# A change to a kernel

A Trainium2 kernel in raw Bass. Each change is traced through the code before it is run; then its result is given, and at the end why.

## The inputs

From the reference program:

~~~python
D_MODEL = 2048
BATCH = 1
SEQ = 256
DEPTH = 1
ATTN_WIDTH = D_MODEL // 2
HEAD_DIM = 64
N_Q_HEADS = ATTN_WIDTH // HEAD_DIM
N_KV_HEADS = 2
GROUP = N_Q_HEADS // N_KV_HEADS
KV_WIDTH = N_KV_HEADS * HEAD_DIM
WINDOW = 128
BLOCK = 128
RNN_WIDTH = D_MODEL - ATTN_WIDTH
RNN_HEAD_DIM = 128
N_RNN_HEADS = RNN_WIDTH // RNN_HEAD_DIM
CHUNK = 64
MIX_WIDTH = ATTN_WIDTH + RNN_WIDTH
D_FF = 4 * D_MODEL
IN_WIDTH = ATTN_WIDTH + 2 * KV_WIDTH + 4 * RNN_WIDTH
SPLITS = tuple(int(s) for s in np.cumsum([ATTN_WIDTH, KV_WIDTH, KV_WIDTH,
                                           RNN_WIDTH, RNN_WIDTH, RNN_WIDTH]))
EPS = 1e-6
DEPTH_2 = 2
MIX = D_MODEL
D_MLA = MIX // 2
D_CONV = MIX - D_MLA
N_HEADS = 8
NOPE_DIM = 128
ROPE_DIM = 64
V_DIM = D_MLA // N_HEADS
QK_DIM = NOPE_DIM + ROPE_DIM
Q_LORA = 512
KV_LORA = 256
ROPE_THETA = 10000.0
Q_BLOCK = 128
CONV_K = 31
IN_COLS = Q_LORA + KV_LORA + ROPE_DIM + D_MLA + 2 * D_CONV + D_CONV
_drawn_inputs = setup_inputs
def setup_inputs(seed=0):
    out = dict(first_inputs(seed))
    for name, value in second_inputs(seed + 1).items():
        if name != "x":
            out[name + "_2"] = value
    return out
def setup_inputs(seed=0):
    import zlib
    import numpy as np
    out = dict(_drawn_inputs(seed))
    spreads = {}
    factors = {'rnn_lb_logits': 8.0,
     'ada_b_2': 4.919,
     'norm_g_2': 3.803,
     'q_lat_g_2': 8.0,
     'kv_lat_g_2': 8.0,
     'q_norm_g_2': 8.0,
     'k_norm_g_2': 8.0,
     'glu_b_2': 8.0,
     'dw_b_2': 8.0,
     'conv_ln_g_2': 5.493,
     'conv_ln_b_2': 8.0,
     'b_pw_2': 8.0}
    for name, (base, spread) in spreads.items():
        noise = np.random.default_rng([zlib.crc32(name.encode()), seed]).standard_normal(out[name].shape)
        drawn = base * np.exp(spread * noise) if base else spread * noise
        out[name] = __import__('jax').numpy.asarray(drawn.astype(out[name].dtype))
    for name, factor in factors.items():
        out[name] = (out[name] * factor).astype(out[name].dtype)
    return out
~~~

## The kernel

This version passes the check below. Parts that the changes do not touch are left out, as marked.

~~~python
from contextlib import ExitStack
import numpy as np
import concourse.bass as bass
from concourse import mybir
F32 = mybir.dt.float32
F32R = mybir.dt.float32r
U32 = mybir.dt.uint32
I32 = mybir.dt.int32
ACT = mybir.ActivationFunctionType
ALU = mybir.AluOpType
AX = mybir.AxisListType
EPS = 1e-6
# ... lines 13 to 15 left out
NHL = 4
LAG = 4
# ... lines 18 to 20 left out
def columns():
# ... lines 22 to 65 left out
        tt = np.array([b * 2 * m + m + i for b in range(64 // m) for i in range(m)])[None, :]
# ... lines 67 to 89 left out
        self.e, self.signals, self.passed = e, signals, {}
    def wait_ge(self, name, value):
        if self.passed.get(name, 0) < value:
            self.passed[name] = value
            self.e.wait_ge(self.signals[name], value)
def step(nk):
    return max(2, nk // 2)
class Course:
# ... lines 98 to 108 left out
    def start(self, strand):
        self.strands.append(strand)
        return strand
# ... lines 112 to 129 left out
    def begin(self, n):
        for j in range(n.first, n.first + n.count):
            _, _, nk, w, _ = self.halves[j]
# ... lines 133 to 153 left out
        self.first, self.count, self.k0, self.kts, self.width = first, count, k0, kts, width
        self.pair, self.taken, self.before, self.done = pair, taken, before, first + count
        self.staggered, self.onto = staggered, onto
def weight_course(t):
# ... lines 158 to 164 left out
    def weights(tensor, which, k0=0, k1=None, pair=None):
        nonlocal turn
        kts, widths = sizes[tensor]
        for g in which:
# ... lines 169 to 171 left out
            for k in range(k0, k1 or kts, 8 if tensor == "w_up" else 4):
                nk = 8 if tensor == "w_up" else min(4, kts - k)
# ... lines 174 to 212 left out
    group, first, stored, taken, before = {}, 0, 0, 0, {}
    for tensor, g, k0, k1, kts, w, pair in order:
        count = (k1 - k0) // (4 if tensor == "w_up" else 2)
        mark = None
        if k1 == kts:
# ... lines 218 to 221 left out
                mark = ("g_mul", 8 * int(tensor[7]) + 2 * g + 2)
# ... lines 223 to 226 left out
            elif tensor == "w_down" and g in (4, 5):
                mark = ("y_sum", 2 * g - 6)
            elif tensor == "w_down" and g >= 6:
                mark = ("y_gain", 2 * g + 2)
            elif tensor == "w_up":
# ... lines 232 to 235 left out
        staggered = (tensor, g) in (("w_out", 3), ("w_down", 7)) or (tensor[:6] == "w_out2" and g == 3)
        n = Group(first, count, k0, kts, w, pair, mark, None if k0 else before.get(pair), staggered,
                  tensor == "w_down" and g >= 6)
        before[pair] = mark
        group[(tensor, g) if k1 == kts else (tensor, g, "half")] = n
        first += count
    return chunks, group
# ... lines 243 to 249 stand in the diff
    "rope_v rope_t up_low up_sum up_relu up_sq up_h up_l "
    "gc uz taps0 taps1 l_sq l_ss l_rms l_root l_mul l_h l_l "
    "q_rope_sq h_sq h_sum h_rope_sum h_ms h_root h_gain h_rot h_sin h_rope h_wide h_apply "
    "a_score a_in a_top a_exp a_add a_probs a_tp a_pt a_pv a_out o_h o_l "
    "n_sum n_part n_mean n_sub n_sq n_ss n_ms n_root n_scale n_silu p_h p_l pw g_mm g_col g_out g_row g_mul x2"
).split()
def tiles(nc, ctx):
    ncol, nconst = columns()[1], constant_places()[1]
# ... lines 258 to 260 left out
    sb(ctx, "X", [128, 2, 2048])
# ... lines 262 to 269 left out
    sb(ctx, "PK", [128, ncol])
    sb(ctx, "CN", [128, nconst])
    sb(ctx, "Y", [128, 2, 2048])
# ... lines 273 to 279 left out
    for i in range(8):
        m[f"PS{i}"] = ctx.enter_context(nc.psum_tensor(f"PS{i}", [128, 512], F32))
# ... lines 282 to 284 left out
        sb(c, "FR", [128, 8, 256])
# ... lines 286 to 288 left out
        sb(c, "VA", [128, 2, 128])
        sb(c, "SINK", [128, 16])
        sb(c, "S", [128, 8, 384])
# ... lines 292 to 294 left out
        sb(c, "LB", [128, 2, 8])
# ... lines 296 to 324 left out
                sb(f, "GT", [128, 2048])
# ... lines 326 to 342 left out
def views(m):
    col, place = columns()[0], constant_places()[0]
    def pk(name):
# ... lines 346 to 356 left out
PAIRS = (0, 4, 1, 5, 2, 6, 3, 7)
TURNED_BY = ((2, 4, 6, 8), (3, 4, 6, 8), (3, 4, 6, 8), (3, 4, 6, 8))
V4 = "p (h c t) -> p h c t"
def tensor_program(e, m, signals, plan):
    chunks, group = plan
    pe = Queue(e, signals)
    pk, cn = views(m)
    ident, ones = cn("ident"), cn("ones")
    bank = [m[f"PS{i}"] for i in range(8)]
    free = {}
    HTh, HTl, Y, VT = m["HTh"], m["HTl"], m["Y"], m["VT"]
# ... lines 368 to 371 left out
    course = Course(chunks, split, adaptive)
    def small():
        b = course.small_bank()
        if b in free:
            pe.wait_ge(*free[b])
        return b
    def mm(b, c0, c1, lhs, rhs, st, sp, rows=slice(0, 128)):
        return e.matmul(bank[b][rows, c0:c1], lhs, rhs, start=st, stop=sp, skip_group_check=True)
    def row_products(bk, cols, rows, tt, ah, al, wh, wl, at, first, final):
# ... lines 381 to 402 stand in the diff
            pe.wait_ge("split", j + 1)
            for kk in range(nk):
                pe.wait_ge(*ready(2 * (j - n.first) + kk))
            op = tile(j, nk, 0)
# ... lines 407 to 412 stand in the diff
            free[2 * n.pair] = free[2 * n.pair + 1] = n.taken
    def products(n, act_h, act_l, ready, cols=None, rows=None, early=None):
        if n.before:
            pe.wait_ge(*n.before)
        if n.pair >= 2 and n.k0 == 0 and not n.onto:
            for b in (2 * n.pair, 2 * n.pair + 1):
                pe.wait_ge(*free[b])
        bk = [bank[2 * n.pair], bank[2 * n.pair + 1]]
        kt = n.k0
        for j, nk in course.begin(n):
            wh, wl, w = m[f"WH{j % NHL}"], m[f"WL{j % NHL}"], n.width
            pe.wait_ge("split", j + 1)
            for kk in range(nk):
                first, final = kt == 0 and not n.onto, kt == n.kts - 1
                ah, al = act_h(kt), act_l(kt)
                if early and j == n.first:
# ... lines 429 to 434 left out
                    pe.wait_ge(*ready(kt))
# ... lines 436 to 441 left out
                pe.wait_ge(*ready(kt))
# ... lines 443 to 455 left out
    def spread_sum(b, of, ready=None):
        for i in range(8):
            if ready:
                pe.wait_ge(*ready(i))
# ... lines 460 to 462 left out
    def joint_products(n, ready, turning):
        if n.before:
            pe.wait_ge(*n.before)
        bk = [bank[2 * n.pair], bank[2 * n.pair + 1]]
        kt = 0
        for j, nk in course.begin(n):
            wh, wl = m[f"WH{j % NHL}"], m[f"WL{j % NHL}"]
            pe.wait_ge("split", j + 1)
            for kk in range(nk):
                if turning and j == n.first and kk == 2:
                    course.beat()
                pe.wait_ge(*ready(kt))
# ... lines 475 to 482 left out
    def keep_warm(n):
        b = 4 + (course.turn + 1) % 4
        pe.wait_ge(*free[b])
# ... lines 486 to 490 left out
    def turn(q):
        for kt in range(16):
            b = small()
            pe.wait_ge("id", 16)
            pe.wait_ge("xs", 8 * q + TURNED_BY[q][kt // 4])
            for tt in range(2):
                op = e.transpose(bank[b][:, 128 * tt:128 * tt + 128], Y[:, tt, 128 * kt:128 * kt + 128], ident)
            op.then_inc(signals["turned"], 1)
            free[b] = ("ht_l", 16 * q + kt + 1) if q < 2 else ("ht_v", 16 * (q - 2) + kt + 1)
            if kt % (4 if q == 1 else 2) == (3 if q == 1 else 1):
                yield
    def h_ready(q):
        return lambda kt: ("ht_l", 16 * q + kt + 1)
    def h_early(q):
        return lambda kt: ("ht_h", 16 + kt + 1) if q < 2 else ("ht_v", 16 * (q - 2) + kt + 1)
    flags = set()
    def attention():
        QA, KA, VA, S = m["QA"], m["KA"], m["VA"], m["S"]
        PT = Y[:, 0, 0:1536].rearrange("p (a b) -> p a b", a=4)
# ... lines 510 to 516 stand in the diff
                        pair.append(small())
                    pe.wait_ge(*group["w_in", 2].taken)
                    pe.wait_ge(*group["w_in", g].taken)
                    for lo, b in zip((0, 64), pair):
                        mm(b, 0, 128, QA[lo:lo + 64, j, 0:128], KA[lo:lo + 64, 0:128], True, False)
                    for k, (lo, b) in enumerate(zip((0, 64), pair)):
                        mm(b, 128, 384, QA[lo:lo + 64, j, 128:256], KA[lo:lo + 64, :], False, True).then_inc(
                            signals["score"], 1)
                        free[b] = ("score_in", 8 * g + n + k + 1)
                if n == 9 and g == 0:
                    b = small()
                    for v in range(2):
# ... lines 529 to 552 stand in the diff
        pe.wait_ge("cn", 16)
        pe.wait_ge("att_sq", 1)
        spread_sum(b, lambda i: S[:, i, 0:256]).then_inc(signals["att_ss"], 1)
        free[b] = ("att_part", 1)
# ... lines 557 to 560 left out
        mm(b, 0, 256, ones, m["MXB"][:, :], True, True).then_inc(signals["att_ss"], 1)
        free[b] = ("att_root", 1)
        yield
        yield
    def recurrence():
        KK = m["KK"]
        for hh in range(2):
# ... lines 568 to 570 left out
            for n in range(20):
                if n == 4:
                    for half in range(2):
                        b = small()
                        pe.wait_ge("r_key", hh + 1)
                        pe.wait_ge(*group["w_in", 5 + hh].taken)
# ... lines 577 to 600 left out
    def head_outputs():
        HS, SR = m["HS"], m["S"][:, :, 0:256]
        VR = Y[:, 1, :].rearrange("p (t d) -> p t d", t=2)
        for hh in range(2):
            AD = flat(m["FR"][:, 4 * hh:4 * hh + 4, :]).rearrange("p (g t) -> p g t", g=8)
            for n in range(7):
                for i in range(2 * n, 2 * n + 2) if n < 2 else ():
# ... lines 608 to 612 left out
                    pe.wait_ge(*group["w_in", 7 + hh].taken)
                    mm(b, 0, 128, v0, AD[:, 2 * i, :], True, True)
                    mm(b, 128, 256, v0, m["AXX"][:, hh, i, :], False, False)
                    mm(b, 128, 256, v1, AD[:, 2 * i + 1, :], False, True).then_inc(signals["r_head"], 1)
# ... lines 617 to 715 left out
    def attend(L):
        QN, QP, KN, KP, V2, S2 = m["QN"], m["QP"], m["KN"], m["KP"], m["V2"], m["S2"]
        PT = flat(VT[:, :, :])[:, 0:768].rearrange("p (a b) -> p a b", a=2)
# ... lines 719 to 780 left out
    def gate_rows(L):
# ... lines 782 to 785 left out
        e.transpose(bank[b][0:16, 0:128], m["MODC"][:, L, 2, :], ident).then_inc(signals["g_mm"], 1)
        free[b] = ("g_col", L + 1)
# ... lines 788 to 818 left out
    for cg in range(3):
# ... lines 820 to 826 left out
    for half in range(2):
        ready = lambda kt: ("up_l", 16 * half + kt // 2 + 1)
        for g in range(16):
            joint_products(group["w_up", 16 * half + g], h, half == 0 and g == 0)
        for cg in range(3 if half else 4):
# ... lines 832 to 834 left out
    for L in range(2):
# ... lines 836 to 864 left out
        for cg in range(2):
            products(group[f"w_out2_{L}", cg, "half"], *mla, rows=(0, 512))
# ... lines 867 to 869 left out
                     lambda kt: ("p_l", 8 * L + kt // 2 + 1), cols=4)
        both = (lambda kt: m["OH"][:, kt, :] if kt < 8 else HTh[:, kt - 8, :],
                lambda kt: m["OL"][:, kt, :] if kt < 8 else HTl[:, kt - 8, :],
# ... lines 873 to 879 stand in the diff
    chunks, group = plan
    dve = Queue(e, signals)
    pk, cn = views(m)
    ident = cn("ident")
    mask_words = cn("masks").bitcast(U32)
    bank = [m[f"PS{i}"] for i in range(8)]
    X, Y, ST, HTh, HTl, VT = m["X"], m["Y"], m["ST"], m["HTh"], m["HTl"], m["VT"]
    MODC, HS, MXB = m["MODC"], m["HS"], m["MXB"]
    col = columns()[0]
    def tt(name, out, a, b, op):
        return e.tensor_tensor(out, a, b, op).then_inc(signals[name], 1)
    def split(j, i, k0, nk, w, final):
        dve.wait_ge("high", j + 1)
        e.tensor_tensor(m[f"WL{j % NHL}"][:, 0:nk * w], m[f"RAW{i % NRAW}"][:, k0 * w:(k0 + nk) * w],
                        m[f"WH{j % NHL}"][:, 0:nk * w].bitcast(F32), ALU.subtract).then_inc(signals["split"], 1)
    def adaptive(i):
# ... lines 896 to 902 left out
        if k == 15:
            a = col[f"ada_b{layer}"][0] + 16 * third
            dve.wait_ge("pk", 16)
            dve.wait_ge("ada", n)
            tt("ada_col", mod, mod, m["PK"][:, a:a + 16], ALU.add)
    course = Course(chunks, split, adaptive)
# ... lines 909 to 911 left out
    def row_sum(slot, width, first, count, *before):
        dve.wait_ge(*before)
        rows[0] += 1
        e.tensor_reduce(ST[:, slot:slot + width], ST[:, first:first + width * count]
                        .rearrange("p (t c) -> p t c", t=width), AX.X, ALU.add).then_inc(signals["mean"], 1)
    def row_rstd(slot, width=1):
        rows[1] += 1
        s = ST[:, slot:slot + width]
        dve.wait_ge("root", rows[1])
        e.reciprocal(s, s).then_inc(signals["rstd"], 1)
        dve.wait_ge("rstd", rows[1])
    def scaled(t, *cs):
        for c in cs:
            e.tensor_scalar(Y[:, t, 512 * c:512 * c + 512], X[:, t, 512 * c:512 * c + 512], ST[:, 54 + t:55 + t], None,
                            ALU.mult).then_inc(signals["xs"], 1)
    def turn(q):
        gain = pk(("mix_pre", "mlp_pre")[q]) if q < 2 else None
        for kt in range(16):
            b = small()
            if q < 2:
                dve.wait_ge("ht_h", 16 * q + kt + 1)
                e.scalar_tensor_tensor(HTl[:, kt, :], b[:, 0:256], gain[:, kt:kt + 1], HTh[:, kt, :].bitcast(F32),
                                       ALU.mult, ALU.subtract).then_inc(signals["ht_l"], 1)
            else:
                dve.wait_ge("ht_v", 16 * (q - 2) + kt + 1)
                tt("ht_l", HTl[:, kt, :], VT[:, kt % 4, :], HTh[:, kt, :].bitcast(F32), ALU.subtract)
# ... lines 938 to 940 left out
    def attention():
        S, MX, SM = m["S"], m["MX"], m["SM"]
        RB, OA = MXB, m["QA"]
        def pairs(v):
            return v.rearrange("p (k j) -> p k j", k=2)
        for g in range(2):
# ... lines 947 to 953 stand in the diff
                    dve.wait_ge("cn", 16)
                    dve.wait_ge("score", 8 * g + n)
                    if g:
# ... lines 957 to 961 left out
                if n == 8:
# ... lines 963 to 965 left out
                    e.tensor_reduce(MX[:, 0, :], S[:, :, PARTS[0]], AX.X, ALU.max).then_inc(signals["top"], 1)
                if n == 9:
                    e.tensor_reduce(MX[:, 1, :], S[:, :, PARTS[1]], AX.X, ALU.max).then_inc(signals["top"], 1)
# ... lines 969 to 979 left out
                if n in (12, 14):
# ... lines 981 to 988 left out
                    for h in (2 * half, 2 * half + 4):
                        for i in range(2):
                            op = e.tensor_tensor(S[:, h:h + 2, PARTS[i]], S[:, h:h + 2, PARTS[i]],
                                                 SM[:, i, h:h + 2].rearrange("p (h o) -> p h o", o=1)
                                                 .broadcast_to([128, 2, PARTS[i].stop - PARTS[i].start]), ALU.mult)
# ... lines 994 to 1002 stand in the diff
        course.small_bank()
        yield
        yield
# ... lines 1006 to 1011 left out
        for i in range(8):
            if i == 4:
                yield
            e.scalar_tensor_tensor(OA[:, i, :], OA[:, i, :], pk("attn_gain")[:, i:i + 1], RB[:, :], ALU.mult,
                                   ALU.mult).then_inc(signals["att_out"], 1)
    def forget_bounds():
        dve.wait_ge("pk", 16)
        tt("lb", m["LB"][:, 1, :], pk("lb0"), pk("lb1"), ALU.subtract)
    def recurrence():
# ... lines 1021 to 1042 left out
        for hh in range(2):
# ... lines 1044 to 1050 left out
            for n in range(20):
                if n == 1:
                    dve.wait_ge("r_f", hh + 1)
# ... lines 1054 to 1261 left out
    def heads(L):
        KV, HS, SQR, COS, SIN = m["KV"], m["HS"], m["SQR"], m["COS"], m["SIN"]
        for u, rope, turns in ((2 * L, 1, 1), (2 * L + 1, 4, 5)):
# ... lines 1265 to 1270 left out
            turned = []
# ... lines 1272 to 1390 left out
        cols = slice(512 * cg, 512 * cg + 512)
        tt("y_sum", Y[:, i, cols], bank[2 * n.pair + i][:, :], Y[:, i, cols], ALU.add)
    def gained(r, n, cg, i):
        cols = slice(512 * cg, 512 * cg + 512)
# ... lines 1395 to 1406 left out
            e.scalar_tensor_tensor(x, y, ST[:, 42 + i:43 + i], x, ALU.mult, ALU.add).then_inc(signals["x_up"], 1)
# ... lines 1408 to 1469 left out
    for cg in range(3):
# ... lines 1471 to 1498 left out
    for half in range(2):
# ... lines 1500 to 1506 left out
        for cg in range(4):
# ... lines 1508 to 1513 left out
            for i in range(2) if half and cg < 3 else ():
                if i == 0 and cg < 2:
                    dve.wait_ge("half_done", n.done)
# ... lines 1517 to 1520 left out
    for L in range(2):
# ... lines 1522 to 1531 left out
        dve.wait_ge("x_sq", 8 * L + 20)
        e.memset(m["UV"][:, :, 0:30], 0.0).then_inc(signals["uz"], 1)
        def glued(g, c0):
            n = group[f"w_in2_{L}", g]
            for j, _ in course.begin(n):
                if j < n.done - 1:
                    continue
                dve.wait_ge("half_done", n.done)
                dve.wait_ge("uz", L + 1)
                dve.wait_ge(*group[f"w_in2_{L}", g + 1].taken)
# ... lines 1542 to 1546 left out
                op.then_inc(signals["taken"], 1)
# ... lines 1548 to 1569 left out
        for cg in range(2):
# ... lines 1571 to 1573 left out
        for g in range(2):
            n = group[f"w_pw_{L}", g]
            course.group(n)
            dve.wait_ge("half_done", n.done)
            dve.wait_ge(*group[f"w_in2_{L}", 9].taken)
            for f in range(4):
                op = e.scalar_tensor_tensor(CG[:, 4 * g + f, :],
                                            bank[2 * n.pair + f // 2][:, 256 * (f % 2):256 * (f % 2) + 256],
                                            pk(f"b_pw{L}")[:, 4 * g + f:4 * g + f + 1], CG[:, 4 * g + f, :], ALU.add,
                                            ALU.mult)
            op.then_inc(signals["taken"], 1)
# ... lines 1585 to 1587 left out
        for cg in range(4):
            n = group[f"w_out2_{L}", cg]
            cols = slice(512 * cg, 512 * cg + 512)
            if cg == 3 and L == 0:
                gates(1)
            course.group(n)
            dve.wait_ge("g_row", 16 * L + 16)
# ... lines 1595 to 1600 stand in the diff
                    continue
                for t in range(2) if cg < 3 else (i,):
                    tt("g_mul", Y[:, t, cols], bank[2 * n.pair + t][:, :], m["GT"][:, cols], ALU.mult)
                for t in range(2) if cg < 3 else (i,):
                    dve.wait_ge("g_mul", 8 * L + 2 * cg + t + 1)
                    tt("x2", X[:, t, cols], X[:, t, cols], Y[:, t, cols], ALU.add)
                if cg == 3 and L == 0:
                    if i == 0:
                        course.cut_ahead(1)
                    else:
                        scaled(0, 0, 1)
                    row_sum(54 + i, 1, 44 + 4 * i, 4, "x_sq", 20 + 7 + i)
# ... lines 1613 to 1618 stand in the diff
    pk, cn = views(m)
    bank = [m[f"PS{i}"] for i in range(8)]
    X, Y, ST, HTh, HTl, VT = m["X"], m["Y"], m["ST"], m["HTh"], m["HTl"], m["VT"]
    MODC, HS, MXB = m["MODC"], m["HS"], m["MXB"]
    def split(j, i, k0, nk, w, final):
        act.wait_ge(f"raw{i % NRAW}", 16 * (i // NRAW + 1))
        if j >= NHL:
            act.wait_ge("half_done", j - NHL + 1)
        e.activation(m[f"WH{j % NHL}"][:, 0:nk * w], m[f"RAW{i % NRAW}"][:, k0 * w:(k0 + nk) * w],
# ... lines 1628 to 1630 left out
    course = Course(chunks, split, adaptive)
# ... lines 1632 to 1634 left out
    EPS_COL, EPS_HEADS = ST[:, 61:62], ST[:, 60:61]
    def row_root(slot, width=1):
        rows[0] += 1
        act.wait_ge("mean", rows[0])
        e.activation(ST[:, slot:slot + width], ST[:, slot:slot + width], ACT.Sqrt, scale=1.0 / 2048.0,
                     bias=EPS_COL).then_inc(signals["root"], 1)
    def root_table():
        e.activation(ST[:, 63:64], ST[:, 62:63], ACT.Sqrt)
    def turn(q):
        L = q - 2
        if q < 2:
            act.wait_ge("pk", 16)
# ... lines 1647 to 1650 left out
        for kt in range(16):
            b = small()
            act.wait_ge("turned", 16 * q + kt + 1)
            if q < 2:
                e.activation(HTh[:, kt, :], b[:, 0:256], ACT.Copy, scale=gain[:, kt:kt + 1]).then_inc(
                    signals["ht_h"], 1)
            else:
                e.activation(HTh[:, kt, :], b[:, 0:256], ACT.Identity, scale=ST[:, kt:kt + 1],
                             bias=MODC[:, L, 0, kt:kt + 1])
                if kt >= 4:
                    act.wait_ge("ht_l", 16 * q + kt - 3)
                e.activation(VT[:, kt % 4, :], b[:, 0:256], ACT.Identity, scale=ST[:, kt:kt + 1],
                             bias=MODC[:, L, 0, kt:kt + 1]).then_inc(signals["ht_v"], 1)
# ... lines 1664 to 1666 left out
    def attention():
        S, MX, SM, OA = m["S"], m["MX"], m["SM"], m["QA"]
        PT = Y[:, 0, 0:1536].rearrange("p (a b) -> p a b", a=4)
# ... lines 1670 to 1676 stand in the diff
                for h in (n - 10, n - 6) if 10 <= n < 14 else ():
                    act.wait_ge("top_neg", g + 1)
                    for i in range(2):
                        op = e.activation(S[:, h, PARTS[i]], S[:, h, PARTS[i]], ACT.Exp, bias=MX[:, 2 + i, h:h + 1],
                                          accum_out=SM[:, i, h:h + 1])
                if n == 11:
                    act.wait_ge("soft_sink", 2 * g + 2)
# ... lines 1684 to 1695 stand in the diff
                    e.activation(PT[:, k % 4, :], turned[:, 0:384], ACT.Copy).then_inc(signals["pt"], 1)
                if n == 10 and g == 0:
                    act.wait_ge("va_mm", 1)
                    e.activation(m["VA"][:, :, :], values[:, 0:256].rearrange("p (t d) -> p t d", t=2),
# ... lines 1700 to 1708 stand in the diff
        act.wait_ge("pt_mm", 16)
        e.activation(S[:, :, 0:256], OA[:, :, :], ACT.Square).then_inc(signals["att_sq"], 1)
        yield
# ... lines 1712 to 1719 left out
        e.activation(MXB[:, :], b[:, 0:256], ACT.Sqrt, scale=1.0 / (32 * 1024.0), bias=EPS_COL).then_inc(
            signals["att_root"], 1)
        yield
    def recurrence():
# ... lines 1724 to 1726 left out
        for hh in range(2):
# ... lines 1728 to 1730 left out
            for n in range(20):
                if n == 1:
                    act.wait_ge("r_f", hh + 1)
# ... lines 1734 to 1767 left out
    def head_outputs():
        HS, SR = m["HS"], m["S"][:, :, 0:256]
        for hh in range(2):
            OR = m["FR"][:, 4 * hh:4 * hh + 4, :]
            for n in range(7):
# ... lines 1773 to 1783 left out
                if n == 4:
                    act.wait_ge("r_ss", hh + 1)
                    act.wait_ge("r_wide", 2 * hh)
                    e.activation(HS[0:64, :], b[0:64, 0:256], ACT.Sqrt, scale=1.0 / 128.0, bias=EPS_COL[0:64, :]).then_inc(
# ... lines 1788 to 1817 left out
    def convolution(L, c0):
        UV, UG = m["UV"], m["UG"]
        dw = pk(f"dw_w{L}").rearrange("p (c j) -> p c j", j=31)
        for turn_ in course.tap_steps(L, c0):
            for c in range(c0, c0 + 4) if turn_[0] == 0 else ():
                act.wait_ge(*group[f"w_in2_{L}", c0].taken)
                e.activation(UG[:, c, :], UV[:, c, 0:256], ACT.Identity, scale=dw[:, c, 0:1],
                             bias=pk(f"dw_b{L}")[:, c:c + 1]).then_inc(signals[f"taps{c0 // 4}"], 1)
# ... lines 1826 to 1861 left out
    def heads(L):
        QP, KV, HS, SQR = m["QP"], m["KV"], m["HS"], m["SQR"]
        for u, rope in ((2 * L, 1), (2 * L + 1, 4)):
            while u % 2 and ("queries", L) not in flags:
                yield
            for n in range(11):
# ... lines 1868 to 1886 left out
                if n == 5:
# ... lines 1888 to 1891 left out
                    e.activation(HS[:, :], bank[at][:, 0:256], ACT.Sqrt, scale=1.0 if u % 2 else 1.0 / 192.0,
                                 bias=EPS_HEADS if u % 2 else EPS_COL).then_inc(signals["h_root"], 1)
# ... lines 1894 to 1899 left out
    def attend(L):
        S2, MX, SM = m["S2"], m["MX2"], m["SM2"]
        MG = Y[:, 0, :].rearrange("p (h t) -> p h t", h=8)
        PT = flat(VT[:, :, :])[:, 0:768].rearrange("p (a b) -> p a b", a=2)
        while ("scores", L) not in flags:
            yield
        for n in range(26):
# ... lines 1907 to 1918 left out
            if n % 2 and 3 <= n < 19:
                h = (n - 3) // 2
                act.wait_ge("a_top", 16 * L + 2 * h + 2)
                for i in range(2):
                    op = e.activation(S2[:, h, PARTS[i]], S2[:, h, PARTS[i]], ACT.Exp, scale=-1.0,
                                      bias=MX[:, i, h:h + 1], accum_out=SM[:, i, h:h + 1])
# ... lines 1925 to 1934 left out
            if n % 2 == 0 and 6 <= n < 22:
                turned = small()
# ... lines 1937 to 1939 left out
    def channel_norm(L, taps):
# ... lines 1941 to 1943 left out
        for n in range(15):
# ... lines 1945 to 1958 left out
            if n == 9:
                act.wait_ge("n_ss", 2 * L + 2)
                e.activation(MXB[:, :], b[:, 0:256], ACT.Sqrt, scale=1.0 / (32 * 1024.0), bias=EPS_COL).then_inc(
                    signals["n_root"], 1)
            for f in (2 * n - 20,) if 10 <= n < 14 else ():
                act.wait_ge("n_scale", 4 * L + f // 2 + 1)
                for i in (f, f + 1):
                    op = e.activation(UG[:, i, :], UG[:, i, :], ACT.Silu, scale=pk(f"ln_g{L}")[:, i:i + 1],
                                      bias=pk(f"ln_b{L}")[:, i:i + 1])
                op.then_inc(signals["n_silu"], 1)
                act.wait_ge("n_silu", 4 * L + f // 2 + 1)
                act.wait_ge("half_done", group[f"w_in2_{L}", 9].done)
# ... lines 1971 to 1982 left out
    def store_T(n, dst, func=ACT.Copy, scale=1.0):
        act.wait_ge("half_done", n.done)
# ... lines 1985 to 1988 left out
    def store_R(n, dst):
        act.wait_ge("half_done", n.done)
# ... lines 1991 to 1993 left out
    def store_biased(n, dst, func, bias):
        act.wait_ge("half_done", n.done)
        for f in range(4):
            op = e.activation(dst(f), bank[2 * n.pair + f // 2][:, 256 * (f % 2):256 * (f % 2) + 256], func,
                              bias=bias[:, f:f + 1])
        op.then_inc(signals["stored"], 1)
    def square_sum(src, junk, r, cg, i):
        if r or cg or i:
            act.wait_ge("y_sq", 8 * r + 2 * cg + i)
        e.activation(junk, src, ACT.Square, accum_out=ST[:, 32 + 4 * i + cg:33 + 4 * i + cg]).then_inc(
            signals["y_sq"], 1)
    def row_square(r, i, c):
        at = slice(512 * c, 512 * c + 512)
        act.wait_ge("x_up", 8 * r + 4 * i + c + 1)
        e.activation(Y[:, i, at], X[:, i, at], ACT.Square,
                     accum_out=ST[:, 44 + 4 * i + c:45 + 4 * i + c]).then_inc(signals["x_sq"], 1)
# ... lines 2010 to 2015 left out
    def second_rows(r, n, junk):
        square_sum(bank[2 * n.pair + 1][:, :], junk, r, 3, 1)
# ... lines 2018 to 2023 left out
        row_square(r, 1, 2)
        row_square(r, 1, 3)
        row_root(55)
# ... lines 2027 to 2033 stand in the diff
        at = slice(1024 * c, 1024 * c + 1024)
        act.wait_ge(name, 16)
        e.activation(Y[:, 1, at], X[:, 1, at], ACT.Square, accum_out=ST[:, 46 + c:47 + c]).then_inc(signals["x_sq"], 1)
# ... lines 2037 to 2043 left out
    QA, KA, FR, QR = m["QA"], m["KA"], m["FR"], m["QR"]
    VR = Y[:, 1, :].rearrange("p (t d) -> p t d", t=2)
    GR = Y[:, 0, :].rearrange("p (h t) -> p h t", h=8)
    n = group["w_in", 2]
    course.group(n)
    act.wait_ge("half_done", n.done)
    e.activation(KA[:, :], bank[2 * n.pair][:, 0:256], ACT.Copy)
    e.activation(MXB[:, :], bank[2 * n.pair][:, 256:512], ACT.Copy).then_inc(signals["stored"], 1)
    def queries(g):
# ... lines 2053 to 2058 stand in the diff
        if g == 0:
            act.wait_ge("lb", 1)
            e.activation(LB[:, 0, :], LB[:, 1, :], ACT.Sigmoid).then_inc(signals["lb_sig"], 1)
            act.wait_ge("lb_sig", 1)
# ... lines 2063 to 2073 stand in the diff
    queries(0)
    side_a = course.start(attention())
    projections(0)
# ... lines 2077 to 2079 left out
    for g in range(2):
        course.group(group["w_in", 7 + g])
        store_R(group["w_in", 7 + g], lambda i: VR[:, i, 512 * g:512 * g + 512])
    side_h = course.start(head_outputs())
    side_m = course.start(attention_half())
    for g in range(2):
        course.group(group["w_in", 9 + g])
# ... lines 2087 to 2090 left out
    act.wait_ge("half_done", group["w_in", 10].done)
    for i in (0, 4):
        act.wait_ge("r_done", i // 4 + 1)
        e.activation(HTh[:, 8 + i:12 + i, :], FR[:, i:i + 4, :], ACT.Copy).then_inc(signals["mix_h"], 1)
    act.wait_ge("r_wide", 4)
    e.dma_start(HS[:, :].bitcast(I32), t["positions"].broadcast_to([128, 256])).then_inc(signals["pos"], 16)
    act.wait_ge("mix_l", 4)
    e.dma_start(m["GB1"][:, :], t["mix_post"].broadcast_to([128, 2048])).then_inc(signals["gain"], 16)
    course.start(modulation())
    for cg in range(4):
# ... lines 2101 to 2104 left out
        for i in range(2):
            if cg == 3 and i == 0:
                act.wait_ge("tile0", 1)
            else:
                act.wait_ge("half_done", n.done)
# ... lines 2110 to 2120 left out
    def hidden_parts(j, half, g):
# ... lines 2122 to 2129 left out
        if half:
            act.wait_ge("half_done", group["w_down", 3].done)
        e.activation(flat(m["Uh"][:, 2 * g:2 * g + 2, :]), u, ACT.Copy).then_inc(signals["up_h"], 1)
    def post_gain(cg):
        cols = slice(512 * cg, 512 * cg + 512)
        act.wait_ge("up_l", 32)
        act.wait_ge("y_gain", 8 + 2 * cg)
        e.dma_start(UR[1], t["mlp_post"][:, cols].broadcast_to([128, 512])).then_inc(signals["gain"], 16)
    for half in range(2):
        for g in range(16):
# ... lines 2140 to 2145 left out
            act.wait_ge("half_done", n.done)
            act.wait_ge("up_l", max(16 * half + g - 1, 0))
            for i in range(2):
                e.activation(UR[g % 2][:, 256 * i:256 * i + 256], bank[2 * n.pair + i][:, 256:512], ACT.Copy).then_inc(
                    signals["up_low"], 1)
        for cg in range(4):
            n = group["w_down", 4 * half + cg]
            cols = slice(512 * cg, 512 * cg + 512)
            if half:
# ... lines 2155 to 2163 left out
                for i in range(2) if cg < 3 else ():
                    if cg < 2:
                        act.wait_ge("y_sum", 2 * cg + i + 1)
# ... lines 2167 to 2176 left out
    act.wait_ge("tile0", 2)
    first_rows(1, n, UR[0])
    act.wait_ge("half_done", n.done)
# ... lines 2180 to 2182 left out
    for L in range(2):
# ... lines 2184 to 2200 left out
        act.wait_ge("half_done", n.done)
        e.activation(flat(KV[:, 0:2, :]), bank[2 * n.pair][:, :], ACT.Copy)
        e.activation(KV[:, 2, :], bank[2 * n.pair + 1][:, 0:256], ACT.Copy).then_inc(signals["stored"], 1)
# ... lines 2204 to 2236 left out
        for cg in range(2):
            course.group(group[f"w_out2_{L}", cg, "half"])
        course.drain(side, norm)
        for g in range(2):
            course.group(group[f"w_pw_{L}", g])
            for i in range(4 * g, 4 * g + 4, 2):
                act.wait_ge(*group[f"w_pw_{L}", g].taken)
                e.activation(HTh[:, i:2 + i, :], CG[:, i:i + 2, :], ACT.Copy).then_inc(signals["p_h"], 1)
        for cg in range(4):
# ... lines 2246 to 2249 left out
            for i in range(2) if L == 0 else ():
                if cg == 3 and i == 0:
                    course.cut_ahead(1)
                act.wait_ge("x2", 2 * cg + i + 1)
                e.activation(Y[:, i, cols], X[:, i, cols], ACT.Square,
                             accum_out=ST[:, 44 + 4 * i + cg:45 + 4 * i + cg]).then_inc(signals["x_sq"], 1)
                if cg == 3:
                    row_root(54 + i)
def sync_program(e, m, signals, plan, t):
    chunks, group = plan
    sp = Queue(e, signals)
    nconst = constant_places()[1]
    halves, adaptive, emptied = 0, 0, []
    for kind, _, nk, *_ in chunks:
        if kind == "w":
            halves += nk // step(nk)
            emptied.append(("split", halves))
        else:
            adaptive += 1
            emptied.append(("ada", adaptive))
# ... lines 2270 to 2288 stand in the diff
def program(nc, t):
    with ExitStack() as ctx:
        m = tiles(nc, ctx)
        signals = {name: ctx.enter_context(nc.semaphore(name)) for name in SIGNALS}
# ... lines 2293 to 2317 left out
        cols = w[:, c:c + n] if order is None else w[:, order[c:c + n]]
# ... lines 2319 to 2321 left out
def kernel(**inputs):
# ... lines 2323 to 2353 left out
    pk = np.zeros((128, ncol), np.float32)
# ... lines 2355 to 2396 left out
~~~

## The check

Each version is built for the chip and then run in the instruction-level simulator with its race detector on. The run must end, and the outputs must be finite and agree with the reference within bounds. A version can fail by a data race, a semaphore race, a deadlock, NaN or inf, wrong values, a read of memory that it has not written, or a refusal by the build. The simulator fills memory that was never written with NaN and refuses most reads of bytes that still belong to an earlier tile. The race detector takes semaphore waits and drains, with what follows from them, as order. Queue order serves between TensorE's matmuls and transposes, except in the row-tile case below; on another engine it does not order a compute instruction's write after an earlier compute instruction's read, whatever the distance. It also counts as data races, when nothing orders them, two engines on one PSUM bank and 32-partition quadrant, reads included; two matmuls from different row tiles of one tiling mode into one bank and quadrant; and two Pool instructions in which different Q7 cores both read or both write the same 16 partitions, the cores being counted from each operand's start partition. A wait on an engine's compute instruction covers its earlier compute instructions. Most reads of SBUF or PSUM bytes last written under another tensor's name are refused, padding included.

## Change 1, to the kernel above

~~~diff
--- before.py
+++ after.py
@@ -243,7 +243,7 @@
 SIGNALS = (
     "raw0 raw1 raw2 raw3 x0 x0b x1 x1b pk id cn c sink gain pos out "
     "high split half_done stored taken ada ada_col c_act "
-    "warm mean root rstd xs turned ht_v ht_h ht_l x_sq x_up mix_h mix_l tile0 y_sum y_sq y_gain "
+    "warm mean root rstd xs turned ht_v ht_h ht_l x_sq x_up mix_h mix_l tile0 tile1 y_sum y_sq y_gain "
     "va_mm va score score_in top top_neg soft_exp soft_sink soft_add probs pt_mm pt pv oa att_sq att_part att_ss att_ms att_root att_out "
     "ones_row lb lb_sig r_f r_log r_key r_cum r_last r_att r_diag r_gap r_exp0 r_edge r_cross r_ax "
     "r_diff r_exp r_pair r_level r_head r_out r_sq r_ss r_ms r_root r_wide r_unit r_done "
@@ -381,22 +381,22 @@
         c, width = rows
         sh, sl = ah[:, 128 * tt:128 * tt + 128], al[:, 128 * tt:128 * tt + 128]
         mh, ml = wh[:, at + c:at + c + width], wl[:, at + c:at + c + width]
-        out = bk[1][:, width * tt:width * tt + width] if cols else bk[tt][:, 0:width]
+        out = bk[1][:, width * tt:width * tt + width] if cols else bk[tt][:, c:c + width]
         st = first and not (cols and tt)
         e.matmul(out, sh, mh, start=st, stop=False, skip_group_check=True)
         e.matmul(out, sh, ml, start=False, stop=False, skip_group_check=True)
         return e.matmul(out, sl, mh, start=False, stop=final, skip_group_check=True)
-    def staggered(n, act_h, act_l, ready):
+    def staggered(n, act_h, act_l, ready, last=False):
         if n.before:
             pe.wait_ge(*n.before)
         if n.pair >= 2 and not n.onto:
             for b in (2 * n.pair, 2 * n.pair + 1):
                 pe.wait_ge(*free[b])
         bk = [bank[2 * n.pair], bank[2 * n.pair + 1]]
-        def tile(j, nk, tt):
+        def tile(j, nk, tt, columns=(0, n.width)):
             for kk in range(nk):
                 kt = 2 * (j - n.first) + kk
-                op = row_products(bk, None, (0, n.width), tt, act_h(kt), act_l(kt), m[f"WH{j % NHL}"],
+                op = row_products(bk, None, columns, tt, act_h(kt), act_l(kt), m[f"WH{j % NHL}"],
                                   m[f"WL{j % NHL}"], kk * n.width, kt == 0 and not n.onto, kt == n.kts - 1)
             return op
         for j, nk in course.begin(n):
@@ -407,6 +407,12 @@
             if j < n.done - LAG:
                 tile(j, nk, 1).then_inc(signals["half_done"], 1)
         op.then_inc(signals["tile0"], 1)
+        if last:
+            for c in (0, 256):
+                for j in range(n.done - LAG, n.done):
+                    op = tile(j, 2, 1, (c, 256))
+                op.then_inc(signals["tile1"], 1)
+            return
         for j in range(n.done - LAG, n.done):
             tile(j, 2, 1).then_inc(signals["half_done"], 1)
         if n.pair >= 2:
@@ -510,7 +516,7 @@
         for g in range(2):
             while ("query", g) not in flags:
                 yield
-            for n in range(24):
+            for n in range(25):
                 if n < 8 and n % 2 == 0:
                     j, pair = 4 * g + n // 2, []
                     for _ in range(2):
@@ -529,24 +535,24 @@
                         op = e.transpose(bank[b][:, 128 * v:128 * v + 128], m["MXB"][:, 128 * v:128 * v + 128], ident)
                     op.then_inc(signals["va_mm"], 1)
                     free[b] = ("va", 1)
-                if 13 <= n < 21:
-                    h = PAIRS[n - 13]
+                if 14 <= n < 22:
+                    h = PAIRS[n - 14]
                     b = small()
-                    pe.wait_ge("probs", 4 * g + (n - 13) // 4 * 2 + h // 4 + 1)
+                    pe.wait_ge("probs", 4 * g + (n - 14) // 4 * 2 + h // 4 + 1)
                     for c in range(3):
                         op = e.transpose(bank[b][:, 128 * c:128 * c + 128], S[:, h, 128 * c:128 * c + 128], ident)
                     op.then_inc(signals["pt_mm"], 1)
-                    free[b] = ("pt", 8 * g + n - 12)
-                if 16 <= n < 24 and n % 2 == 0:
+                    free[b] = ("pt", 8 * g + n - 13)
+                if 17 <= n < 25 and n % 2:
                     b = small()
-                    pe.wait_ge("pt", 8 * g + n - 14)
+                    pe.wait_ge("pt", 8 * g + n - 15)
                     pe.wait_ge("va", 1)
                     for c0, keys, v in ((0, slice(0, 256), 0), (128, slice(256, 384), 1)):
                         for k, lo in enumerate((0, 64)):
-                            op = mm(b, c0, 256, VA[:, v, lo:lo + 64], PT[:, (n - 16 + k) % 4, keys], v == 0, v == 1,
+                            op = mm(b, c0, 256, VA[:, v, lo:lo + 64], PT[:, (n - 17 + k) % 4, keys], v == 0, v == 1,
                                     slice(lo, lo + 64))
                     op.then_inc(signals["pv"], 1)
-                    free[b] = ("oa", 4 * g + (n - 16) // 2 + 1)
+                    free[b] = ("oa", 4 * g + (n - 17) // 2 + 1)
                 yield
         yield
         b = small()
@@ -873,7 +879,7 @@
                 lambda kt: ("o_l", 4 * L + kt // 2 + 1) if kt < 8 else ("p_l", 8 * L + kt // 2 + 1))
         for cg in range(3):
             products(group[f"w_out2_{L}", cg], *both, rows=(0, 512))
-        staggered(group[f"w_out2_{L}", 3], *both)
+        staggered(group[f"w_out2_{L}", 3], *both, last=L == 1)
         if L == 0:
             keep_warm(12)
 def vector_program(e, m, signals, plan):
@@ -947,7 +953,7 @@
             while ("query", g) not in flags:
                 yield
             sink = pairs(m["SINK"][:, :])[:, :, 4 * g:4 * g + 4]
-            for n in range(24):
+            for n in range(25):
                 if 1 <= n <= 8:
                     i = PAIRS[n - 1]
                     slope = float(np.exp2(np.float32(-8.0 * (4 * g + i % 4 + 8 * (i // 4) + 1) / 16)))
@@ -994,9 +1000,9 @@
                         op.then_inc(signals["probs"], 1)
                 if n == 9 and g == 0:
                     course.small_bank()
-                if 13 <= n < 21:
+                if 14 <= n < 22:
                     course.small_bank()
-                if 16 <= n < 24 and n % 2 == 0:
+                if 17 <= n < 25 and n % 2:
                     course.small_bank()
                 yield
         yield
@@ -1595,6 +1601,8 @@
             for i in range(2):
                 if cg == 3 and i == 0:
                     dve.wait_ge("tile0", 3 + L)
+                elif cg == 3 and L:
+                    continue
                 else:
                     dve.wait_ge("half_done", n.done)
                 if cg < 3 and i:
@@ -1613,6 +1621,12 @@
                     row_rstd(54 + i)
         if L == 0:
             scaled(1, 0, 1)
+    for k in range(2):
+        cols = slice(1536 + 256 * k, 1792 + 256 * k)
+        dve.wait_ge("tile1", k + 1)
+        tt("g_mul", Y[:, 1, cols], bank[2 * n.pair + 1][:, 256 * k:256 * k + 256], m["GT"][:, cols], ALU.mult)
+        dve.wait_ge("g_mul", 16 + k)
+        tt("x2", X[:, 1, cols], X[:, 1, cols], Y[:, 1, cols], ALU.add)
 def scalar_program(e, m, signals, plan, t):
     chunks, group = plan
     act = Queue(e, signals)
@@ -1670,7 +1684,7 @@
         for g in range(2):
             while ("query", g) not in flags:
                 yield
-            for n in range(24):
+            for n in range(25):
                 if n < 8 and n % 2 == 0:
                     course.small_bank()
                     course.small_bank()
@@ -1684,12 +1698,12 @@
                     e.activation(MX[:, 0:2, :], MX[:, 0:2, :], ACT.Exp).then_inc(signals["soft_exp"], 1)
                 if n == 13:
                     op.then_inc(signals["soft_exp"], 1)
-                if 17 <= n < 25 and n % 2:
-                    j = 4 * g + (n - 17) // 2
+                if 18 <= n < 26 and n % 2 == 0:
+                    j = 4 * g + (n - 18) // 2
                     act.wait_ge("pv", j + 1)
                     e.activation(OA[:, j, :], sums[:, 0:256], ACT.Copy).then_inc(signals["oa"], 1)
-                if 14 <= n < 22:
-                    k = n - 14
+                if 15 <= n < 23:
+                    k = n - 15
                     act.wait_ge("pt_mm", 8 * g + k + 1)
                     if 8 * g + k >= 4:
                         act.wait_ge("pv", 4 * g + k // 2 - 1)
@@ -1700,9 +1714,9 @@
                                  ACT.Copy).then_inc(signals["va"], 1)
                 if n == 9 and g == 0:
                     values = small()
-                if 13 <= n < 21:
+                if 14 <= n < 22:
                     turned = small()
-                if 16 <= n < 24 and n % 2 == 0:
+                if 17 <= n < 25 and n % 2:
                     sums = small()
                 yield
         act.wait_ge("oa", 8)
@@ -2027,7 +2041,6 @@
     e.dma_start(X[:, 1, 0:1024], t["x"][0, 128:256, 0:1024]).then_inc(signals["x1"], 16)
     e.dma_start(X[:, 1, 1024:2048], t["x"][0, 128:256, 1024:2048]).then_inc(signals["x1b"], 16)
     e.dma_start(m["CN"][:, 0:128], t["cn"][:, 0:128]).then_inc(signals["id"], 16)
-    e.dma_start(m["PK"][:, :], t["pk"]).then_inc(signals["pk"], 16)
     act.wait_ge("warm", 3)
     root_table()
     for c, name in enumerate(("x1", "x1b")):
@@ -2053,6 +2066,15 @@
         course.group(group["w_in", g])
         store_T(group["w_in", g], QA[:, 4 * g:4 * g + 4, :], scale=0.125)
         flags.add(("query", g))
+    def forget(g):
+        LB = m["LB"]
+        act.wait_ge("lb_sig", 2)
+        act.wait_ge(*group["w_in", 3 + g].taken)
+        for i in range(4 * g, 4 * g + 4):
+            op = e.activation(FR[:, i, :], FR[:, i, :], ACT.Identity, scale=LB[:, 1, i:i + 1], bias=LB[:, 0, i:i + 1])
+            if i % 4 == 3:
+                op.then_inc(signals["r_f"], 1)
+            yield
     def projections(g):
         LB = m["LB"]
         course.group(group["w_in", 3 + g])
@@ -2063,11 +2085,7 @@
             e.activation(LB[:, 1, :], LB[:, 0, :], ACT.Identity, scale=-1.0, bias=ST[:, 62:63]).then_inc(
                 signals["lb_sig"], 1)
         store_T(group["w_in", 3 + g], FR[:, 4 * g:4 * g + 4, :], ACT.Sigmoid)
-        act.wait_ge("lb_sig", 2)
-        act.wait_ge(*group["w_in", 3 + g].taken)
-        for i in range(4 * g, 4 * g + 4):
-            op = e.activation(FR[:, i, :], FR[:, i, :], ACT.Identity, scale=LB[:, 1, i:i + 1], bias=LB[:, 0, i:i + 1])
-        op.then_inc(signals["r_f"], 1)
+        course.start(forget(g))
         course.group(group["w_in", 5 + g])
         store_T(group["w_in", 5 + g], QR[:, 4 * g:4 * g + 4, :], ACT.Silu)
         flags.add(("proj", g))
@@ -2270,19 +2288,22 @@
     e.dma_start(m["X"][:, 0, 0:1024], t["x"][0, 0:128, 0:1024]).then_inc(signals["x0"], 16)
     e.dma_start(m["X"][:, 0, 1024:2048], t["x"][0, 0:128, 1024:2048]).then_inc(signals["x0b"], 16)
     for i, (_, src, nk, w, *_) in enumerate(chunks):
+        if i == 0:
+            sp.wait_ge("x0", 16)
         if i == 1:
+            e.dma_start(m["PK"][:, :], t["pk"]).then_inc(signals["pk"], 16)
             sp.wait_ge("x0b", 16)
         if i == NRAW:
             e.dma_start(m["CN"][:, 128:nconst], t["cn"][:, 128:nconst]).then_inc(signals["cn"], 16)
         if i >= NRAW:
             sp.wait_ge(*emptied[i - NRAW])
         e.dma_start(m[f"RAW{i % NRAW}"][:, 0:nk * w], src).then_inc(signals[f"raw{i % NRAW}"], 16)
-    for cg in range(4):
-        for i in range(2):
-            cols = slice(512 * cg, 512 * cg + 512)
-            sp.wait_ge("x2", 8 + 2 * cg + i + 1)
-            e.dma_start(t["out"][0, 128 * i:128 * i + 128, cols], m["X"][:, i, cols]).then_inc(signals["out"], 16)
-    sp.wait_ge("out", 8 * 16)
+    pieces = [(i, slice(512 * cg, 512 * cg + 512)) for cg in range(4) for i in range(2)]
+    pieces[-1:] = [(1, slice(1536, 1792)), (1, slice(1792, 2048))]
+    for k, (i, cols) in enumerate(pieces):
+        sp.wait_ge("x2", 8 + k + 1)
+        e.dma_start(t["out"][0, 128 * i:128 * i + 128, cols], m["X"][:, i, cols]).then_inc(signals["out"], 16)
+    sp.wait_ge("out", 16 * len(pieces))
     for i in range(NRAW):
         sp.wait_ge(f"raw{i}", 16 * len(range(i, len(chunks), NRAW)))
 ROPE_STEPS = 17
~~~

### Trace

1. Hunks in order.
- `SIGNALS`: `tile1` is added.
- `row_products`: without `cols` the output becomes `bk[tt][:, c:c + width]`.
- `staggered`: gains `last`. `tile` takes columns; the last LAG halves of row tile 1 run in two 256-column passes, each incrementing `tile1`, with no `half_done`.
- Attention on PE, DVE and ACT: the loop goes from 24 to 25 trips; transposes, PT copies, pv and oa move one trip later.
- `w_out2_1` group 3 is called with `last=True`.
- DVE tail: two half-width `g_mul`/`x2` pairs on `bank[2 * n.pair + 1]`.
- PK load: moves from the ACT queue to SP, after chunk 0.
- `forget(g)`: the FR affine becomes a strand.
- Output stores: nine pieces instead of eight, on `x2` and `out`.

2. Does `row_products` still index properly? For `columns=(0, n.width)`, c is 0 and the output is `0:512` as before. For (256, 256), the weight slice is `at + 256:at + 512` with `at = kk * 512`, and the output is columns 256:512. Weights and output match. The visible `products` callers without `cols` pass `rows=(0, 512)`, so c is 0 there. Some callers are left out.

3. Accumulation in the split passes. `w_out` groups have 16 k-tiles and two per half, so count is 8 and `n.done - LAG` is first+4. Halves first..first+3 accumulate kt 0..7 over all 512 columns of row tile 1; kt 0 has `start`. The pass c=0 then runs kt 8..15 into columns 0:256, and c=256 repeats them into 256:512. No second `start` occurs, since kt==0 is not in the range, so the has_written bits are kept. The arithmetic is right.

4. Missing `half_done`. Four increments disappear at the end. The latest half j = T-1 waits in ACT's split for `half_done >= T-1-4+1 = T-4`. Increments through first+3 give exactly T-4, this being the last group. DVE's wait on `n.done` for cg 3, L 1 is avoided: i=0 waits `tile0 >= 3 + 1` and i=1 meets `elif cg == 3 and L: continue`. ACT's square loop is empty for L=1; lines 2246 to 2249 are left out. No printed wait is starved. WH/WL slots: four halves in four slots, and no later split overwrites them, so rereading them in the second pass is safe.

5. Counts in the DVE tail. Before it, `g_mul` is 8 from layer 0, 6 from cg 0..2 and 1 from cg 3 row 0: 15. The k=0 multiply makes 16, and `dve.wait_ge("g_mul", 16 + k)` asks 16; k=1 makes and asks 17. `x2` likewise reaches 17. SP asks `8 + k + 1` for k=0..8, the last 17, with `pieces` in the same order. `out` totals 9 × 16. `n` is still group `w_out2_1`, 3. These counts agree.

6. What is PE doing when DVE passes `tile1 >= 1`? PE runs:
`for c in (0, 256): for j in ...: op = tile(j, 2, 1, (c, 256))` then `op.then_inc(signals["tile1"], 1)`.
After the first increment there is no wait; PE goes on with 4 halves × 2 k-tiles × 3 = 24 matmuls into `bk[1][:, 256:512]`. At that value DVE passes `dve.wait_ge("tile1", 1)` and issues
`tt("g_mul", Y[:, 1, cols], bank[2 * n.pair + 1][:, 0:256], ...)`.
`bk[1]` is `bank[2 * n.pair + 1]`: the same [128, 512] F32 tensor. 512 fp32 values are 2 KiB, so it is one whole bank. Both use all 128 partitions, thus all four quadrants.

7. Might disjoint columns save it? The Trainium skill's PSUM page states that TensorE writing and VectorE reading one bank and quadrant collide even when the columns differ, and that the hardware does not arbitrate. The check also counts two engines on one bank and quadrant. Might something order them? The only signal from PE that DVE takes is `tile1 >= 1`, which covers the c=0 pass and what preceded it. The c=256 matmuls follow the increment, and PE waits on nothing from DVE; `g_mul` 16 is not waited on by PE. The k=0 read and the second 24 matmuls are therefore unordered on every schedule. This is a PSUM bank conflict. The k=1 read waits `tile1 >= 2` and is ordered after everything.

8. Row tile 0's read, by contrast, is `bank[2 * n.pair]`, another bank, after `tile0`; its overlap with row tile 1's matmuls is harmless.

9. Attention shift. PE transposes at n=14..21, pv at 17, 19, 21, 23. The wait `pt >= 8g + n - 15` gives 2, 4, 6, 8, and PT slots `(n - 17 + k) % 4` run 0,1 / 2,3 / 0,1 / 2,3. ACT copies k=n-15 at n=15..22, with the unchanged wait on `pv`. oa runs at n=18, 20, 22, 24, inside range(25). Small-bank claims come in one order on all three engines: a transpose bank, then the pv bank on odd trips. `sums` is used on even trips before being replaced. The `probs` values are unchanged: 4g + 0 or 2, plus h//4 + 1. That part holds.

10. PK and `forget`. SP waits `x0`, sends chunk 0, then PK; `turn(0)` and DVE wait `pk` 16, and no ACT instruction precedes SP's issue of it in a cycle that can be seen. `forget` increments `r_f` once per g, after its fourth activation. ACT's recurrence waits `r_f >= hh + 1` on the same queue, so it must be traced after the strand's four yields; the strand starts before group 5+g's halves, but the recurrence's gate and Course's stepping are left out. No fault is shown there.

11. Weighing: the only fault established is the tail's bank sharing between the DVE multiply of columns 0:256 and the PE pass over 256:512. It is certain, and the counts around it let the program reach it. The forecast is a data race, reported as a PSUM bank conflict in the last output group.

Verdict before the run: it fails with a data race (chance of passing: 4 in 100).

### Result

The version failed with a data race.

~~~text
PsumBankConflict: PSUM bank conflict (core 0): DVE READ(PS7) and the earlier PE WRITE(PS7) both use PSUM bank 7, partitions 0-31, and nothing orders them: the earlier instruction is PE instruction #11914 and engine DVE is only synchronized with PE instructions through #11895.
Prior Instruction I-13133 :  PE Matmult out=[dt.float32@PS7_set+256:[[512, 128], [1, 256]]] in=[dt.float32r@WH3_set+256:[[1024, 128], [1, 256]], dt.float32r@HT_set+3200:[[8192, 128], [1, 128]]] start_tensor_calc=False stop_tensor_calc=False tile_size=(128, 128) tile_position=(0, 0) 
Current Instruction I-16892 : DVE TensorTensor wait:S[tile1]>=1 out=[dt.float32@Y_set+3584:[[4096, 128], [1, 256]]] in=[dt.float32@PS7_set:[[512, 128], [1, 256]], dt.float32@GT_set+1536:[[2048, 128], [1, 256]]] op=AluOpType.mult  update:S[g_mul]++1
~~~

## Trying a fix

Steps 6 and 7 found this fault: DVE's `g_mul`, waiting `tile1` >= 1, reads PS7 columns 0:256 while PE's matmul #11914 writes PS7+256, beyond #11895. PE must wait for that read, `g_mul` 16, before its second pass.

~~~diff
--- before.py
+++ after.py
@@ -410,4 +410,6 @@
         if last:
             for c in (0, 256):
+                if c:
+                    pe.wait_ge("g_mul", 16)
                 for j in range(n.done - LAG, n.done):
                     op = tile(j, 2, 1, (c, 256))
~~~

Fifteen `g_mul` increments precede the tail, so 16 means that the first half has been read from PS7. That multiply needs only `tile1` 1, already given, so no cycle arises, and increment 17 follows `tile1` 2. The split passes, the halved stores and the other moves stay. The remaining risk is a later fault hidden by this one, such as a left-out wait or a wrong value; the counts in the trace make that unlikely. Chance of passing: 91 in 100.

The patched version passed the check.

The run confirms that ordering PE's second pass after `g_mul` 16 removes the conflict and brings no deadlock; the patched version was not run on a chip. It is a cure that orders the second pass after the read it protects. It gives up overlap of the first `g_mul` with the second pass; the first `x2` add and its store may still overlap that pass.

## Why change 1 failed

The rule that decides is in the Trainium skill's PSUM page and in the check: accesses of two engines to one bank and 32-partition quadrant have to be ordered, and disjoint columns do not help. Before the change, DVE read row 1 only after `dve.wait_ge("half_done", n.done)`, when the group's last matmul had finished.

A run on a chip of the failing version could go wrong as well: the page says that the hardware does not arbitrate, raises `PSUM_COLLISION`, and mostly returns wrong data to colliding reads. This kernel was not run on a chip.

The trace in hindsight. The forecast was right, and for the reported cause; steps 6 and 7 decided it. The run of the patched version bears this out, since one wait between the two passes was enough. Recounted, the semaphore values stand: `half_done` ends at the count that the last split asks for, `g_mul` and `x2` each reach 17, and `out` is 9 × 16.

Step 2 rested partly on callers left out, and step 10 on the unseen recurrence gate and `Course` stepping. The patched version keeps the attention shift, the moved PK load, the `forget` strand and the split tail, so the check accepts them together. No second fault showed.

To carry over. When a PSUM output is split into column passes so that an engine can read the first part early, check that the later passes write another bank or another quadrant, or wait for that read; a semaphore after the first pass orders only what came before it.
